# A change to a kernel

A Trainium2 kernel in Tile. Each change is traced through the code before it is run; then its result is given, and at the end why.

## The inputs

From the reference program:

~~~python
D_MODEL = 1024
BATCH = 1
SEQ = 512
DEPTH = 2
HEAD_DIM = 64
MIX_WIDTH = D_MODEL
ATT_Q_HEADS = (MIX_WIDTH // 2) // HEAD_DIM
ATT_KV_HEADS = 2
ATT_GROUP = ATT_Q_HEADS // ATT_KV_HEADS
ATT_WIDTH = ATT_Q_HEADS * HEAD_DIM
ATT_KV_WIDTH = ATT_KV_HEADS * HEAD_DIM
WINDOW = 128
BLOCK = 128
RWKV_HEADS = (MIX_WIDTH // 4) // HEAD_DIM
RWKV_WIDTH = RWKV_HEADS * HEAD_DIM
DECAY_LORA = 64
ICLR_LORA = 64
GATE_LORA = 128
RWKV_GN_EPS = 64e-5
CONV_WIDTH = MIX_WIDTH - ATT_WIDTH - RWKV_WIDTH
CONV_K = 3
ATT_PROJ_WIDTH = ATT_WIDTH + 2 * ATT_KV_WIDTH
RWKV_SIZES = (RWKV_WIDTH, RWKV_WIDTH, RWKV_WIDTH, DECAY_LORA, ICLR_LORA, GATE_LORA)
RWKV_PROJ_WIDTH = 3 * RWKV_WIDTH + DECAY_LORA + ICLR_LORA + GATE_LORA
CONV_PROJ_WIDTH = 3 * CONV_WIDTH
PROJ_WIDTH = ATT_PROJ_WIDTH + RWKV_PROJ_WIDTH + CONV_PROJ_WIDTH
D_FF = 2816
N_MOD = 9
EPS = 1e-6
GRID_W = 64
CTX_LEN = 256
D_MIX = D_MODEL
MLSTM_HEADS = 4
MLSTM_WIDTH = D_MIX // 2
MLSTM_HD = MLSTM_WIDTH // MLSTM_HEADS
def setup_inputs(seed=0):
    out = dict(first_inputs(seed))
    for name, value in second_inputs(seed + 1).items():
        if name != "x":
            out[name + "_2"] = value
    return out
def setup_inputs(seed=0):
    import zlib
    import numpy as np
    out = dict(_drawn_inputs(seed))
    spreads = {}
    factors = {'att_q_gain': 5.88,
     'att_k_gain': 6.168,
     'att_sinks': 10.823,
     'rwkv_w_w2': 8.0,
     'rwkv_a0': 2.925,
     'rwkv_a_w2': 3.176,
     'rwkv_gn_w': 2.806,
     'rwkv_gn_b': 8.0,
     'g_mlstm_norm_2': 12.375,
     'b_dw_2': 8.0,
     'g_conv_ln_2': 12.567,
     'b_conv_ln_2': 33.431,
     'g_post_mix_2': 2.802,
     'g_pre_mlp_2': 2.76,
     'g_post_mlp_2': 2.88}
    for name, (base, spread) in spreads.items():
        noise = np.random.default_rng([zlib.crc32(name.encode()), seed]).standard_normal(out[name].shape)
        drawn = base * np.exp(spread * noise) if base else spread * noise
        out[name] = __import__('jax').numpy.asarray(drawn.astype(out[name].dtype))
    for name, factor in factors.items():
        out[name] = (out[name] * factor).astype(out[name].dtype)
    return out
~~~

## The kernel

This version passes the check below. Parts that the changes do not touch are left out, as marked.

~~~python
import math
from contextlib import ExitStack
import numpy as np
import concourse.bass as bass
import concourse.tile as tile
from concourse import mybir
F32 = mybir.dt.float32
F32R = mybir.dt.float32r
BF16 = mybir.dt.bfloat16
I32 = mybir.dt.int32
AF = mybir.ActivationFunctionType
ALU = mybir.AluOpType
AX = mybir.AxisListType
PSUM = bass.MemoryType.PSUM
D = 1024
T = 512
# ... lines 17 to 19 left out
NH = DFF // 128
# ... lines 21 to 52 left out
def _pack(i):
# ... lines 54 to 60 left out
    for l in range(DEPTH):
# ... lines 62 to 76 left out
        bg = np.zeros((128, 1), f)
        for q in range(4):
            bg[32 * q:32 * q + 4, 0] = i["b_gate_2"][l][q]
        put(f"bg{l}", bg)
# ... lines 81 to 91 left out
    a["ada"] = np.ascontiguousarray(i["w_ada"].transpose(0, 2, 1)).reshape(DEPTH, 72, 128, D)
    a["ada2"] = np.ascontiguousarray(i["w_ada_2"].transpose(0, 2, 1)).reshape(DEPTH, 48, 128, D)
# ... lines 94 to 106 left out
    gates = np.zeros((DEPTH, D, 128), f)
# ... lines 108 to 118 left out
def _consts():
# ... lines 120 to 140 left out
    ang = 2 * np.pi * ((p[:, None] % 64) * (p[None] % 64) % 64) / 64
# ... lines 142 to 144 left out
    def dft(n):
        j = np.arange(n)
        an = 2 * np.pi * (j[:, None] * j[None] % n) / n
        half = np.concatenate([np.cos(an[:, :n // 2 + 2]), -np.sin(an[:, :n // 2])], axis=1) / math.sqrt(n)
        return np.ascontiguousarray(half.reshape(n // 128, 128, n + 2).astype(f))
    quarter = D // 4
    freq = np.exp((-math.log(10000.0) * np.arange(quarter, dtype=f) / quarter).astype(f)).astype(f)
    g = np.zeros((128, 4 * 8 + 4 * 64), f)
    for half, n, off in ((0, 8, 0), (1, 64, 32)):
        an = (freq[:, None] * np.arange(n, dtype=f)[None]).astype(f).astype(np.float64)
        tab = np.concatenate([np.sin(an), np.cos(an)], axis=0)
        g[:, off:off + 4 * n] = tab.reshape(4, 128, n).transpose(1, 0, 2).reshape(128, 4 * n)
    return {"ident": np.eye(128, dtype=f), "c1": c1, "c2": c2, "dft": dft(T), "dftc": dft(TC), "grid": g}
HA, HB = slice(0, 256), slice(256, 512)
PAD_HID = 224
PAD_HID2 = 64
PAD_C = 128
PAD_EP = 64
WPAD = 64
SHIFT = 16
# ... lines 165 to 170 stand in the diff
DEEP = 2
DMORE = 3
PAIR = 4
OFIRST = 3
YORD = (6, 7, 0, 1, 2, 3, 4, 5)
ATT_EVERY = 0.65
DENSE_EVERY = 2
CONV = 1.5
FOUR = 3.6
class MeanSq:
    def __init__(self, k, n=None):
        self.k, self.parts, self.old, self.cnt = k, {}, None, 0
        self.sum = k.one.tile([128, n], F32, name="acc", tag=f"acc{n}") if n else None
    def add(self, src, sl):
        k, nc = self.k, self.k.nc
        n = sl.stop - sl.start
        if self.sum is not None:
            done = all(c in self.parts for c in range(sl.start, sl.stop, 256))
            self.parts.update({c: None for c in range(sl.start, sl.stop, 256)})
            if not done:
                nc.scalar.activation(self.sum[:, sl], src, AF.Square)
                return
        t = k.temp(n, "sqt")
        nc.scalar.activation(t, src, AF.Square)
        if self.sum is not None:
            nc.vector.tensor_add(self.sum[:, sl], self.sum[:, sl], t)
            return
        if self.old is not None:
# ... lines 199 to 201 left out
        if self.old is not None:
            return
        for c in range(0, n, 128):
            part, j = divmod(sl.start + c, 256)
            if part not in self.parts:
                ps = k.pmx.tile([128, 512], F32, name="msq", tag="mx")[:, :4].rearrange("p (j w) -> p j w", w=2)
                nc.tensor.matmul(ps, k.onesP[0:1, 0:128], k.zeros[0:1, :], start=True, stop=False)
                self.parts[part] = [ps, 0]
            p = self.parts[part]
            p[1] += 1
            nc.tensor.matmul(p[0][:, j // 128, :], t[:, c:c + 128], k.meanc, start=False, stop=p[1] == 16 // PAIR)
    def stat(self, sl):
        if self.sum is not None:
            return self.k.stat([self.sum[:, sl]], self.k.meanc, sl.stop - sl.start, (self.k.pmx, "mx"))
        return self.parts.pop(sl.start // 256)[0]
class Norm:
    def __init__(self, k, pool, tag, hs, n, gkey, sh, sc):
# ... lines 219 to 221 left out
        self.X = None
    def __call__(self, acc, sl):
        k, nc = self.k, self.k.nc
        if self.X is None:
            new = lambda: self.pool.tile([128, self.n], F32R, name="xn", tag=self.tag)
            self.X = [(new(), new()) for _ in range(8)]
        n = sl.stop - sl.start
        rs = k.rms_scale(acc, sl)
        for j in range(8):
            t = k.temp(n, "nt")
            g, b = self.gs[:, j:j + 1], self.sh[:, j:j + 1]
            nc.vector.scalar_tensor_tensor(t, self.hs[j][:, sl], g, rs, ALU.mult, ALU.mult)
            hi, lo = self.X[j]
            nc.scalar.activation(hi[:, sl], t, AF.Identity, bias=b)
            nc.vector.scalar_tensor_tensor(lo[:, sl], t, b, hi[:, sl].bitcast(F32), ALU.add, ALU.subtract)
class Kernel:
    def __init__(self, ctx, tc, a):
        self.ctx, self.tc, self.nc, self.a = ctx, tc, tc.nc, a
        nc = self.nc
        pool = lambda name, bufs, **k: ctx.enter_context(tc.tile_pool(name=name, bufs=bufs, **k))
# ... lines 242 to 244 left out
        self.bg = []
        self.one = pool("one", 1)
        self.wraw = pool("wraw", 2)
        self.whp = pool("whp", 4)
        self.wlp = pool("wlp", 4)
        self.modp = pool("modp", 2)
        self.small = pool("small", 4)
        self.tmp = pool("tmp", 3)
        self.xp = pool("xp", 16)
        o = self.one
# ... lines 255 to 260 left out
        nc.vector.memset(self.meanc, 1.0 / D)
# ... lines 262 to 264 left out
    def line_up(self, st, name, n):
        if n:
            st.enter_context(self.tc.tile_pool(name=name, bufs=1)).tile([128, n // 4], F32, name=name, tag=name)
# ... lines 268 to 270 left out
    def temp(self, n, name):
        if n > 256:
            return self.tmp.tile([128, T], F32, name=name, tag="nt")[:, :n]
        if self.more is not None and name != "nt":
            return self.more[0].tile([128, 256], F32, name=name, tag=name, bufs=self.more[1])[:, :n]
        return self.tmp.tile([128, 256], F32, name=name, tag="n2", bufs=3)[:, :n]
    def cond_rows(self, pool, i, after=None):
        nc = self.nc
        out = pool.tile([128, D], F32, name=f"cb{i}", tag=f"cb{i // 2}", bufs=1)
        nc.sync.dma_start(out, self.a["cvec"][i:i + 1, :].to_broadcast([128, D]))
        zero = 0.0
        if after is not None:
            zero = self.small.tile([128, 1], F32, name="zero", tag="zero")
            nc.vector.tensor_scalar(zero.bitcast(I32), after[:, 0:1].bitcast(I32), 0, None, ALU.bitwise_and)
        nc.scalar.activation(out, out, AF.Silu, bias=zero)
        return out
    def ada_piece(self, pool, src, b0, key, j0, cbs, names):
        nc = self.nc
        outs = [self.modp.tile([128, 8], F32, name=n, tag=n) for n in names]
        def step(j):
            raw = pool.tile([128, D], F32, name="adar", tag="adar", bufs=self.adab)
            nc.sync.dma_start(raw, src[b0 + j])
            for cb, ot in zip(cbs, outs):
                junk = pool.tile([128, D], BF16, name="adaj", tag="adaj", bufs=1)
                nc.vector.tensor_tensor_reduce(junk, raw, cb, 1.0, 0.0, ALU.mult, ALU.add, ot[:, j:j + 1])
# ... lines 296 to 298 left out
        self.bg += [lambda j=j: step(j) for j in range(8)]
        return outs
    def spare(self, n=None):
        for _ in range(len(self.bg) if n is None else min(n, len(self.bg))):
            if self.mark is None:
                self.bg.pop(0)()
            else:
                with self.tc.issue_after(self.mark):
                    self.bg.pop(0)()
    def ada1(self, pool, todo, after=None):
        cb = self.cond_rows(pool, 0, after)
        for l, i in todo:
            self.mods[l, i] = self.ada_piece(pool, self.a["ada"][l], 8 * i, f"b_ada{l}", 8 * i, [cb], [f"mod{i}"])[0]
    def ada2(self, pool, l, after=None):
        cbs = [self.cond_rows(pool, 1, after), self.cond_rows(pool, 2, after)]
        for i in (1, 0, 2, 3, 4, 5):
            k = 2 if l == 0 or i < 2 else 1
            self.mods2[l, i] = self.ada_piece(pool, self.a["ada2"][l], 8 * i, f"b_ada2{l}", 8 * i, cbs[:k],
                                              [f"mod{i}", f"modc{i}"][:k])
    def loadw(self, src, pool=None, seg=False):
        nc = self.nc
        srcs = src if isinstance(src, list) else [src]
        raw = self.wraw.tile([128, 1024], F32, name="raw", tag="raw")
        n = 0
        for x in srcs:
            w = x.shape[1]
            nc.sync.dma_start(raw[:, n:n + w], x)
            n += w
        o = SHIFT if seg else 0
        wh = (pool or self.whp).tile([128, 1024 + WPAD], F32R, name="wh", tag="wh")[:, o:o + 1024]
        wl = (pool or self.wlp).tile([128, 1024 + WPAD], F32R, name="wl", tag="wl")[:, o:o + 1024]
        nc.scalar.copy(wh[:, :n], raw[:, :n])
        nc.vector.tensor_sub(wl[:, :n], raw[:, :n], wh[:, :n].bitcast(F32))
        return wh, wl
# ... lines 333 to 348 stand in the diff
            if parts and parts[-1][0] == g[0] and parts[-1][2].stop == g[2].start:
                parts[-1] = (g[0], g[1], slice(parts[-1][2].start, g[2].stop))
            else:
                parts.append(g)
        np_ = len(panels)
        w = panels[0].shape[1]
        two = w <= 512 and np_ % 2 == 0
        if two:
            tail *= 2
        tail = min(tail, np_ - head)
        groups = [(list(range(head)), segs)] if head else []
        groups += [([p, p + 1] if two else [p], parts) for p in range(head, np_ - tail, 1 + two)]
        if tail:
            groups.append((list(range(np_ - tail, np_)), segs))
        for gi, (ps_, sg) in enumerate(groups):
            seg = all(q[2].stop - q[2].start == 256 for q in sg)
            if two:
                W = [x for p in ps_[::2] for t in [self.loadw([panels[p], panels[p + 1]], seg=seg)] for x in ((t, 0), (t, w))]
            else:
                W = [(self.loadw(panels[p], extra if i >= 4 else None, seg), 0) for i, p in enumerate(ps_)]
            side = self.side if head and gi == 0 else 1
            for key, X, sl in sg:
                for c in range(0, len(ps_), side):
                    todo = []
                    for i, (p, (wt, off)) in enumerate(list(zip(ps_, W))[c:c + side]):
                        use = side > 1 or self.ring and gi == len(groups) - 1
                        pool, tag = self.alt if use and self.turn % 4 >= 2 else (self.pmm, "mm") if key == "x" else (self.pmc, "mc")
                        self.turn += 1
                        ps = pool.tile([128, 512], F32, name=tag, tag=tag)[:, :sl.stop - sl.start]
                        todo.append((p, ps, self.mm3_steps(ps, wt, X, sl, off)))
                    for _ in X:
                        for _, _, g in todo:
                            next(g)
                    for p, ps, g in todo:
                        next(g, None)
                        consume(p, key, sl, ps)
                if done and tail and gi == len(groups) - 1:
                    done(key, sl)
            self.spare(1)
    def split(self, hi, lo, src):
        self.nc.scalar.copy(hi, src)
        self.mark = self.nc.vector.tensor_sub(lo, src, hi.bitcast(F32)).ins
    def split_new(self, pool, src, tag, n=T, **k):
        hi = pool.tile([128, n], F32R, name=tag + "h", tag=tag, **k)
        lo = pool.tile([128, n], F32R, name=tag + "l", tag=tag, **k)
        self.split(hi, lo, src)
        return hi, lo
    def scratch(self, name):
        if self.own is None:
# ... lines 398 to 413 left out
    def stat(self, srcs, sel, n, pp):
        nc = self.nc
        nt = n // 128
        w = sel.shape[-1]
        pool, tag = pp
        ps = pool.tile([128, 512], F32, name="stat", tag=tag)[:, :nt * w].rearrange("p (j w) -> p j w", w=w)
        for j in range(nt):
            for k, s in enumerate(srcs):
                nc.tensor.matmul(ps[:, j, :], s[:, j * 128:(j + 1) * 128], sel, start=k == 0, stop=k == len(srcs) - 1)
        return ps
    def spread(self, rs, n, w, pp, wp=None, wb=2):
        nc = self.nc
        pool, tag = pp
        ps = pool.tile([128, 512], F32, name="spr", tag=tag)[:, :n]
        for j in range(n // 128):
            if w == 1:
                lhs = rs[:, j:j + 1].to_broadcast([128, 128])
            else:
                lhs = wp.tile([128, 128], F32, name="wide", tag="wide", bufs=wb)
                nc.vector.tensor_copy(lhs.rearrange("p (w e) -> p w e", w=w),
                                      rs[:, j * w:(j + 1) * w].unsqueeze(2).to_broadcast([128, w, 128 // w]))
            nc.tensor.matmul(ps[:, j * 128:(j + 1) * 128], lhs, self.ident, start=True, stop=True)
        return ps
    def rms_scale(self, acc, sl):
        nc = self.nc
        n = sl.stop - sl.start
        st = acc.stat(sl)
        v = self.scratch("rsv")[:, :n // 128]
        nc.vector.tensor_scalar(v, st[:, :, 0], EPS, None, ALU.add)
        return self.spread(self.rsqrt(v), n, 1, (self.pmx, "mx"))
    def group_rsqrt(self, sq, n, pp, mul, eps):
        st = self.stat([sq], self.c1[:, CI_HS:CI_HS + 2], n, pp)
        v = self.scratch("rsv")[:, :n // 64]
        st = st.rearrange("p j w -> p (j w)")
        if eps is None:
            self.nc.vector.tensor_scalar(v, st, mul, None, ALU.max)
        else:
            self.nc.vector.tensor_scalar(v, st, mul, eps, ALU.mult, ALU.add)
        return self.rsqrt(v)
    def sigmoid(self, dst, src, bias=0.0):
        nc = self.nc
        nc.scalar.activation(dst, src, AF.Tanh, bias=bias, scale=0.5)
        nc.vector.tensor_scalar(dst, dst, 0.5, 0.5, ALU.mult, ALU.add)
    def ffn(self, l, which, norm, gt, nxt, ada=()):
        nc, tc, a = self.nc, self.tc, self.a
# ... lines 459 to 479 stand in the diff
                        sg = sgs.pop((j, sl.start))
                        nc.vector.tensor_mul(sg, sg, ps)
                        self.split(hid[j][0][:, sl], hid[j][1][:, sl], sg)
                panels = [q for j in range(k0, k0 + kc) for q in (wi[j], wi[NH + j])]
                skip = 0
                if pi == 0:
# ... lines 486 to 497 stand in the diff
                    if last:
                        acc.add(self.h[m][:, sl], sl)
                if last:
                    ep = st.enter_context(tc.tile_pool(name="ep1", bufs=max(1, FTAIL - 4)))
                    self.more = (st.enter_context(tc.tile_pool(name="more1", bufs=1)), 4)
                self.sweep([wo[m][:, k0 * 128:(k0 + kc) * 128] for m in range(8)],
                           [("x", hid, HA), ("x", hid, HB)], down, tail=FTAIL if last else 0,
                           done=(lambda key, sl: follow(acc, sl)) if last else None, extra=ep if last else None)
                self.more = None
                k0 += kc
        return follow
    def opening(self, hp, adap, panels, up):
        nc, tc, a = self.nc, self.tc, self.a
        M = self.mods
# ... lines 512 to 518 stand in the diff
            nc.sync.dma_start(self.cols[:, :first], a["cols"][:, :first])
            cb = adap.tile([128, D], F32, name="cb0", tag="cb0")
            for j in range(2):
                t = slice(512 * j, 512 * j + 512)
                ps = self.pmy.tile([128, 512], F32, name="cbp", tag="my")
                nc.tensor.matmul(ps, self.onesP[0:1, 0:128], row[:, t], start=True, stop=True)
                nc.scalar.activation(cb[:, t], ps, AF.Silu)
            ms = MeanSq(self, T)
# ... lines 527 to 533 stand in the diff
            acc = [p.tile([128, 512], F32, name="op", tag=t) for p, t in pools]
            nc.scalar.copy(rs, self.rms_scale(ms, slice(0, T)))
            def product(k, p):
                s = slice(k * 128, (k + 1) * 128)
                (wh, wl), (xh, xl) = W[p], X[k]
                nc.tensor.matmul(acc[p], wl[:, s], xh, start=k == 0, stop=False)
                nc.tensor.matmul(acc[p], wh[:, s], xl, start=False, stop=False)
                nc.tensor.matmul(acc[p], wh[:, s], xh, start=False, stop=k == 7)
# ... lines 542 to 550 stand in the diff
            def block(j):
                jj = slice(j, j + 1)
                t = self.temp(T, "nt")
                nc.vector.scalar_tensor_tensor(t, self.h[j], gs[:, jj], rs, ALU.mult, ALU.mult)
                hi, lo = (self.xp.tile([128, T], F32R, name="xn", tag="x") for _ in range(2))
                nc.scalar.activation(hi, t, AF.Identity, bias=sh[:, jj])
                nc.vector.scalar_tensor_tensor(lo, t, sh[:, jj], hi.bitcast(F32), ALU.add, ALU.subtract)
                X.append((hi, lo))
                for p in range(min(j, n6)):
                    product(j, p)
                if j < n6:
                    for k in range(j + 1):
                        product(k, j)
            mod(0)
            for j in range(8):
                if j < n6:
                    W.append(self.loadw(panels[j], wp if j >= 4 else None))
# ... lines 568 to 571 left out
            for p in range(n6):
                up(p, "x", slice(0, T), acc[p])
            nc.sync.dma_start(self.c1, a["c1"])
            M[0, 2] = self.ada_piece(adap, a["ada"][0], 16, "b_ada0", 16, [cb], ["mod2"])[0]
        return X
    def attention(self, l, ap, qkv, Z):
        nc = self.nc
        pp = (self.pmy, "my")
        kn, v = qkv[4], qkv[5]
        hr = [slice(0, 64), slice(64, 128)]
        def scales(z):
            sq = self.tmp.tile([128, T], F32, name="asq", tag="nt")
# ... lines 584 to 595 left out
        pv = self.pmy.tile([128, 512], F32, name="pvt", tag="my")
# ... lines 597 to 599 left out
        nc.scalar.copy(vt.rearrange("p j e -> p (j e)"), pv)
# ... lines 601 to 605 left out
        def scores(q, qs, j, tp):
            ps = [self.pmy.tile([128, 2, 256], F32, name="sc", tag="my") for _ in hr]
            s = ap.tile([128, 2, 2, 256], F32, name="s", tag="s", bufs=2)
            mx = ap.tile([128, 2, 2], F32, name="amx", tag="amx", bufs=3)
            for i in range(2):
                qt = 2 * tp + i
                k0 = max(qt - 1, 0) * 128
                for g, rows in enumerate(hr):
                    nc.tensor.matmul(ps[g][:, i, (0 if qt else 128):], q[rows, qt * 128:(qt + 1) * 128],
                                     kn[rows, k0:(qt + 1) * 128], start=True, stop=True)
            if tp == 0:
                nc.vector.memset(s[:, 0, :, 0:128], -BIG)
            for g in range(2):
                if tp == 0:
# ... lines 620 to 623 left out
            nc.vector.tensor_reduce(mx, s, AX.X, ALU.max)
            sc = qs[:, 2 * tp:2 * tp + 2, :]
            ns = nsink[:, j].unsqueeze(1).to_broadcast([128, 2, 2])
            nm = ap.tile([128, 2, 2], F32, name="anm", tag="anm", bufs=3)
            nc.vector.tensor_mul(nm, mx, sc)
            nc.vector.scalar_tensor_tensor(nm, nm, -1.0, ns, ALU.mult, ALU.min)
            sm = ap.tile([128, 2, 2, 2], F32, name="asm", tag="asm", bufs=3)
            for i in range(2):
                for g in range(2):
                    nc.scalar.activation(s[:, i, g], s[:, i, g], AF.Exp, bias=nm[:, i, g:g + 1],
                                         scale=sc[:, i, g:g + 1], accum_out=sm[:, 0, i, g:g + 1])
            nc.vector.tensor_sub(sm[:, 1], nm, ns)
# ... lines 636 to 642 left out
        def turned(s, tp):
            out = []
            lo = 0 if tp else 128
            for g in range(2):
                pt = self.pmy.tile([128, 2, 2, 128], F32, name="pt", tag="my")
                for i in range(2):
                    for b in range(2):
                        if 2 * tp + i or b:
                            nc.tensor.transpose(pt[:, i, b, :], s[:, i, g, b * 128:(b + 1) * 128], self.ident)
                ptt = ap.tile([128, 2, 2, 128], F32, name="ptt", tag="ptt", bufs=3)
                nc.scalar.copy(flat(ptt)[:, lo:], flat(pt)[:, lo:])
                out.append(ptt)
            return out
        def values(ptt, po, tp):
            for i in range(2):
                qt = 2 * tp + i
                bs = [1] if qt == 0 else [0, 1]
                for n_, b in enumerate(bs):
                    for g, rows in enumerate(hr):
                        nc.tensor.matmul(po[rows, qt * 128:(qt + 1) * 128], vt[:, qt - 1 + b, rows],
# ... lines 663 to 665 left out
        for j in range(4):
            while qkv[j] is None:
# ... lines 668 to 690 left out
    def rwkv_lora(self, l, rp):
# ... lines 692 to 694 left out
        self.half = rp.tile([128, 4], F32, name="half", tag="half")
# ... lines 696 to 717 left out
    def rwkv_group(self, l, rp, P, p, hf):
        nc = self.nc
        N = 256
        lora, half = self.lora, self.half
# ... lines 722 to 726 left out
        ps = lambda nm: self.pmx.tile([128, 512], F32, name=nm, tag="mx")[:, :N]
        pc = slice(p * 128, (p + 1) * 128)
# ... lines 729 to 746 left out
        pa = ps("pa")
        nc.tensor.matmul(pa, lora[64:128, pc], wa[64:128, :], start=True, stop=True)
        al = tl("al")
        self.sigmoid(al, pa, bias=half[:, 2 + p:3 + p])
# ... lines 751 to 771 left out
        pb = ps("pb")
        nc.tensor.matmul(pb, bd, al, start=True, stop=True)
# ... lines 774 to 795 left out
    def rwkv_chunks(self, rp, p, RAV, BKB, ep, yp):
# ... lines 797 to 810 left out
        for hd in range(2):
            pb = self.pmx.tile([128, 4, 128], F32, name="pbk", tag="mx")
# ... lines 813 to 873 left out
        for i, c in enumerate(cs):
            for hd in range(2):
                nc.tensor.matmul(pS[hr[hd], i, :], GT[:, hd, i, 2, :], GT[:, hd, i, 3, :], start=i == 0, stop=False,
                                 skip_group_check=True)
        for i, c in enumerate(cs):
            for hd in range(2):
                if prev[c] is not None:
                    nc.tensor.matmul(pS[hr[hd], i, :], Gm[hr[hd], i, :], prev[c][hr[hd], :], start=False, stop=i == 3,
                                     skip_group_check=True)
            nc.scalar.mul(SS[:, c, :], pS[:, i, :], ep[:, c, 64:65])
            yield
        py = self.pmx.tile([128, 4, 64], F32, name="py", tag="mx")
        new = [True, True]
        for i, c in enumerate(cs):
            for hd in range(2):
                if prev[c] is not None:
                    nc.tensor.matmul(py[hr[hd], i, :], prev[c][hr[hd], :], Rp[hr[hd], i, :], start=new[hd], stop=False,
                                     skip_group_check=True)
                    new[hd] = False
        for i, c in enumerate(cs):
            for hd in range(2):
                nc.tensor.matmul(py[hr[hd], i, :], GT[:, hd, i, 3, :], GT[:, hd, i, 0, :], start=False, stop=i == 3,
                                 skip_group_check=True)
        nc.scalar.copy(yp.rearrange("p (c t) -> p c t", t=64), py)
    @staticmethod
    def mesh(parts):
        parts = [[g, n, 0.0] for g, n in parts]
        while parts:
            for p in list(parts):
                p[2] += p[1]
                while p[2] >= 1:
# ... lines 905 to 911 left out
    def weave(self, parts):
        for _ in self.mesh(parts):
            pass
    def mix1(self, l, norm, gt, nxt):
# ... lines 916 to 920 left out
        X = norm.X
        segs = [("x", X, HA), ("x", X, HB)]
        with ExitStack() as st:
            rp = st.enter_context(tc.tile_pool(name="rp", bufs=1))
            ap = st.enter_context(tc.tile_pool(name="ap", bufs=1))
            self.side, self.ring = 2, False
            self.rwkv_lora(l, rp)
            P = [rp.tile([128, T], F32, name=f"rin{j}", tag=f"rin{j}") for j in range(8)]
            last = rp.tile([128, 8], F32, name="last", tag="last")
            def take(order):
                def f(p, key, sl, ps):
                    j = order[p]
                    self.shift(l, P[j], ps, j, sl, last[:, j:j + 1])
                return f
            order = [6, 7, 2, 0, 4, 3, 1, 5]
            self.sweep([wi[6 + j] for j in order], segs, take(order), head=GRP)
            Zr, qkv, Z = {}, [None] * 6, [None] * 4
            us, cv = {}, {}
            def conv(b, k, ps):
                if k == 0:
                    u = us[b] = self.tmp.tile([128, T], F32, name="cu", tag="nt")
                    nc.scalar.copy(u, ps)
# ... lines 943 to 952 left out
            def att(j, ps):
# ... lines 954 to 959 left out
                nc.scalar.copy(t, ps)
                qkv[j] = t
            def dense():
                todo = [(j, lambda ps, j=j: att(j, ps)) for j in (4, 5, 0, 1, 2, 3)]
                todo += [(14 + 2 * (1, 2, 0)[k] + b, lambda ps, b=b, k=k: conv(b, k, ps)) for b in range(2) for k in range(3)]
                for j, use in todo:
                    W = self.loadw(wi[j])
                    ps = self.pmm.tile([128, 512], F32, name="mm", tag="mm")
                    yield from self.mm3_steps(ps, W, X, slice(0, T))
                    use(ps)
            def heads(p):
                for hf in range(2):
                    Zr[hf, p] = yield from self.rwkv_group(l, rp, P, p, hf)
                    yield
            def attend():
                while qkv[0] is None:
# ... lines 976 to 979 left out
            def product(W, Zs, m, sl, use):
                ps = self.pmm.tile([128, 512], F32, name="mm", tag="mm")[:, :sl.stop - sl.start]
                yield from self.mm3_steps(ps, W[m // 2], Zs, sl, (m % 2) * 512)
                use(m, "x", sl, ps)
            def rest():
                yield from dense()
                cs = [self.split_new(self.xp, cv[b], "x") for b in range(2)]
                W = [self.loadw(wo[1, z], seg=True) for z in range(4)]
                rs = [tuple(self.xp.tile([128, T], F32R, name="xr", tag="x") for _ in range(2)) for _ in range(2)]
                for hf, sl in enumerate((HA, HB)):
                    for p in range(2):
                        while (hf, p) not in Zr:
                            yield
                        self.split(rs[p][0][:, sl], rs[p][1][:, sl], Zr[hf, p])
                    for m in range(8):
                        yield from product(W, rs + cs, m, sl, out)
            self.weave([(heads(0), 1), (heads(1), 1), (attend(), ATT_EVERY), (rest(), DENSE_EVERY)])
            follow = nxt()
            W = [self.loadw(wo[0, z], seg=True) for z in range(4)]
            for sl in (HA, HB):
                for m in range(8):
                    for _ in product(W, Z, m, sl, out):
                        pass
                    acc.add(self.h[m][:, sl], sl)
                follow(acc, sl)
        return follow
    def block1(self):
        nc, a = self.nc, self.a
        with ExitStack() as st:
            self.psum(st, pmm=2, pmx=3, pmy=3)
# ... lines 1010 to 1016 stand in the diff
            for l in range(DEPTH):
                more = [lambda *z, l=l: self.ada1(z[0], [(l, i) for i in (4, 3, 5, 7, 6, 8)], z[1])]
                n = self.ffn(l, 1, follow, lambda: M[l, 2], mk("g_mix", l, 3), ada=more)
                n = self.mix1(l, n, M[l, 5], mk("g_ffn2", l, 6))
                if l + 1 < DEPTH:
                    more = [lambda *z, l=l: self.ada1(z[0], [(l + 1, i) for i in (1, 0, 2)], z[1])]
                    nx = mk("g_ffn1", l + 1, 0)
                else:
                    more = [lambda *z: self.ada2(z[0], 0, z[1])]
                    nx = self.enter2
                follow = self.ffn(l, 2, n, lambda: M[l, 8], nx, ada=more)
        return follow
    def psum(self, st, **bufs):
        for k, n in bufs.items():
            setattr(self, k, st.enter_context(self.tc.tile_pool(name=k, bufs=n, space=PSUM)))
    def gates(self, mp, ps, bias, n, m0, gM):
        nc = self.nc
        nt = n // 128
        tl = lambda nm, tag: mp.tile([128, T], F32, name=nm, tag=tag, bufs=2)[:, :n]
        G, A, F = tl("gG", "q512"), tl("gA", "k512"), tl("gF", "V512")
        RT = mp.tile([128, T], F32, name="gR", tag="qE", bufs=2)[:, :n]
        nc.scalar.activation(G, ps, AF.Identity, bias=bias)
        nc.scalar.activation(A, G, AF.Abs)
        nc.scalar.activation(A, A, AF.Exp, scale=-1.0)
        nc.scalar.activation(A, A, AF.Ln, bias=1.0)
        nc.vector.scalar_tensor_tensor(A, G, 0.0, A, ALU.min, ALU.subtract)
        nc.gpsimd.memset(RT, 0.0)
        M = gM[:, :n]
        for r, step in ((0, 1), (64, -1)):
            a, b = slice(r, r + 4), slice(r + 32, r + 36)
            nc.vector.tensor_tensor_scan(F[a, ::step], self.onesP[b, 0:1].to_broadcast([4, n]), A[b, ::step],
                                         0.0, ALU.mult, ALU.add)
            nc.vector.tensor_sub(RT[a], G[a], F[a])
            nc.vector.tensor_tensor_scan(M[a, ::step], RT[a, ::step], RT[a, ::step],
                                         0.0 if m0 is None else m0[a, :], ALU.max, ALU.max)
            nc.vector.scalar_tensor_tensor(RT[b], F[a], -1.0, M[a], ALU.mult, ALU.subtract)
        yield
        pt = self.pmx.tile([128, 512], F32, name="gT", tag="mx")[:, :n].rearrange("p (j e) -> p j e", e=128)
# ... lines 1055 to 1057 left out
        gc = mp.tile([128, nt, 4, 4], F32, name=tag, tag=tag)
        for j in range(nt):
            nc.vector.tensor_copy(gc[:, j], pt[:, j, :].rearrange("p (q e) -> p q e", e=32)[:, :, 0:4])
        em = mp.tile([128, nt, 2, 4], F32, name="em", tag=f"em{nt}")
# ... lines 1062 to 1064 left out
    def rows_spread(self, mp, src, name):
        nc = self.nc
        out = mp.tile([128, 2, 4], F32, name=name, tag=name)
        dg = mp.tile([128, 4], F32, name="dg", tag="dg", bufs=2)
        for d, r in enumerate((0, 64)):
            nc.vector.tensor_scalar(dg[r:r + 4, :], self.ident[r:r + 4, r:r + 4], src[r:r + 4, :], None, ALU.mult)
            ps = self.pmx.tile([128, 512], F32, name="rsp", tag="mx")[:, 0:4]
# ... lines 1072 to 1076 left out
        nc.scalar.activation(dst, ps, AF.Copy, scale=w[1])
        nc.vector.scalar_tensor_tensor(dst[:, 1:n], ps[:, 0:n - 1], w[0], dst[:, 1:n], ALU.mult, ALU.add)
        nc.vector.scalar_tensor_tensor(dst[:, 0:n - 1], ps[:, 1:n], w[2], dst[:, 0:n - 1], ALU.mult, ALU.add)
    def state(self, mp, k, V1, ws, hd, n):
        nc = self.nc
        nt = n // 128
        pt = self.pmx.tile([128, 512], F32, name="kT", tag="mx")[:, :n].rearrange("p (j e) -> p j e", e=128)
        for j in range(nt):
            nc.tensor.transpose(pt[:, j, :], k[:, j * 128:(j + 1) * 128], self.ident)
        kw = mp.tile([128, 2, nt, 128], F32, name="kw", tag="kw")
        for d in range(2):
            for j in range(nt):
                nc.vector.tensor_scalar(kw[:, d, j, :], pt[:, j, :], ws[:, j, d, hd:hd + 1], None, ALU.mult)
        ps = self.pmx.tile([128, 512], F32, name="psC", tag="mx")[:, 0:260].rearrange("p (d e) -> p d e", d=2)
        for d in range(2):
            for j in range(nt):
                nc.tensor.matmul(ps[:, d, :], kw[:, d, j, :], V1[:, j, :], start=j == 0, stop=j == nt - 1)
        CT = mp.tile([128, 2, 130], F32, name="CT", tag="CT")
        nc.vector.tensor_copy(CT, ps)
        return CT
    def mlstm_head(self, mp, hd, q, k, V1, M, gt, state, sig, gcol, n):
        nc = self.nc
        nt = n // 128
        _, _, gc, em = gt
        Es, qE = [], []
        for d, r in enumerate((0, 64) if n == T else (32, 96)):
            mb = self.pmx.tile([128, 512], F32, name="mb", tag="mx")[:, :n]
# ... lines 1104 to 1106 left out
            dm = self.tmp.tile([128, T], F32, name="dm", tag="nt")[:, :n].rearrange("p (j e) -> p j e", e=128)
            nc.vector.tensor_add(dm, mb.rearrange("p (j e) -> p j e", e=128), tri.unsqueeze(1).to_broadcast([128, nt, 128]))
            E = mp.tile([128, 1280], F32, name="E", tag="big", bufs=4)
            spans, off = [], 0
            for j in range(nt):
                bias = gc[:, j, 2 * d, hd:hd + 1]
                w = (nt - j if d == 0 else j + 1) * 128
                e = E[:, off:off + w]
                off += w
                spans.append(e)
# ... lines 1117 to 1121 left out
            Es.append(spans)
            if state is not None:
                CT, m0b = state
                x = mp.tile([128, T], F32, name="qE", tag="qE", bufs=2)[:, :n]
                nc.scalar.activation(x, mb, AF.Exp, bias=m0b[:, d, hd:hd + 1], scale=-1.0)
                nc.vector.tensor_mul(x, x, q)
                qE.append(x)
            yield
        for j in range(nt):
            ps = self.pmx.tile([128, 512], F32, name="pS", tag="mx")[:, :n]
# ... lines 1132 to 1160 left out
        rs = self.rsqrt(v)
# ... lines 1162 to 1183 left out
        st = self.stat(sq, self.onesP[:, 0:2], n, (self.pmx, "mx"))
# ... lines 1185 to 1193 left out
    def fourier(self, mp, zs, tab, n, both):
        nc = self.nc
        nt = n // 128
        cs = self.c2[:, CJ_DF:CJ_DF + 256]
        for z in zs:
            big = lambda nm: mp.tile([128, 1280], F32R, name=nm, tag="big", bufs=4)[:, 0:1024].rearrange("p (j e) -> p j e", j=4)
            hi, lo = big("GHh"), big("GHl")
# ... lines 1201 to 1221 left out
    def mix2(self, l, NX, NC, gx, gc, nxt):
# ... lines 1223 to 1229 left out
        SZ = {"x": T, "c": TC}
        keys = ["c", "x"] if need else ["x"]
        with ExitStack() as st:
            mst = st.enter_context(ExitStack())
            up = mst.enter_context(tc.tile_pool(name="up", bufs=1))
            mp = mst.enter_context(tc.tile_pool(name="mp", bufs=1))
            self.side, self.ring = 1, False
            Y = {k: [self.yp.tile([128, SZ[k]], F32, name=f"y{k}{j}", tag=f"y{k}{j}") for j in range(8)] for k in keys}
            U = {k: [up.tile([128, SZ[k] + 30], F32, name=f"cu{k}{b}", tag=f"cu{k}{b}") for b in range(2)] for k in keys}
# ... lines 1239 to 1257 left out
            bg = self.col(f"bg{l}")
# ... lines 1259 to 1273 left out
            ws = mp.tile([128, 2, 2, 4], F32, name="ws", tag="ws")
# ... lines 1275 to 1280 left out
            G = {"c": gC, "x": between(self.gates(mp, pg["x"], bg, T, m0[:, 0:1], gM), 1)}
# ... lines 1282 to 1284 left out
            hi = mp.tile([128, 1280], F32R, name="gMh", tag="big", bufs=4)[:, :T]
# ... lines 1286 to 1288 left out
            kc = self.small.tile([128, 12], F32, name="kc", tag="kc", bufs=2)
            nc.vector.tensor_scalar(kc, self.col(f"qkc{l}", 12, 12), 128 ** -0.5, None, ALU.mult)
            def project(hd):
                K, V, Q = {}, {}, {}
# ... lines 1293 to 1314 left out
                CT = self.state(mp, K["c"], V["c"], ws, hd, TC)
# ... lines 1316 to 1321 left out
            def head(hd, K, V, Q, CT):
# ... lines 1323 to 1326 left out
            def steps(panel, consume):
                W = self.loadw(panel)
# ... lines 1329 to 1362 left out
            ep = st.enter_context(tc.tile_pool(name="ep", bufs=max(1, MTAIL - 4)))
# ... lines 1364 to 1367 left out
    def post(self, l, what, O, po, gx, gc, follow):
        nc = self.nc
        G, acc = {}, {}
        for key, gate in (("x", gx), ("c", gc)):
            if gate is not None:
                G[key] = self.small.tile([128, 8], F32, name="gg", tag="gg")
                nc.vector.tensor_mul(G[key], gate, self.col(f"g_post_{what}{l}", 0, 8))
                acc[key] = MeanSq(self)
        def f(key, sl):
            hs = self.h if key == "x" else self.cx
            n = sl.stop - sl.start
            rs = self.rms_scale(po[key], sl)
# ... lines 1380 to 1390 left out
    def mlp2(self, l, NX, NC, gx, gc, nxt, ada=()):
        nc, tc, a = self.nc, self.tc, self.a
        w1, w2 = a["m1"][l], a["m2"][l]
        with ExitStack() as st:
            need = gc is not None
            SZ = {"x": T, "c": TC} if need else {"x": T}
            pieces = (4,) * 8 if need else (8, 8, 8, 8)
            self.line_up(st, "hpad3", PAD_HID2)
            hp = st.enter_context(tc.tile_pool(name="hp3", bufs=2 * pieces[0]))
            sst = st.enter_context(ExitStack())
            adap = sst.enter_context(tc.tile_pool(name="adap2", bufs=1)) if ada else None
            eh = None if need else st.enter_context(tc.tile_pool(name="ep3", bufs=max(1, HLAST - 4)))
            self.side, self.ring = 1, False
            segs = [("x", NX.X, HA), ("x", NX.X, HB)] + ([("c", NC.X, HA)] if need else [])
            O = {k: [self.yp.tile([128, n], F32, name=f"o{k}{m}", tag=f"y{k}{m}") for m in range(8)] for k, n in SZ.items()}
            po = {k: MeanSq(self, SZ[k]) for k in SZ}
            k0 = 0
            for pi, kc in enumerate(pieces):
                last = pi == len(pieces) - 1
                o = {"x": 0, "c": 3 * SHIFT}
                hid = {k: [tuple(hp.tile([128, n + (64 if o[k] else 0)], F32R, name="hid", tag=f"hid{k}")[:, o[k]:o[k] + n]
                                 for _ in range(2)) for _ in range(kc)] for k, n in SZ.items()}
                def up(p, key, sl, ps):
                    t = self.tmp.tile([128, T], F32, name="hr", tag="nt")[:, :sl.stop - sl.start]
                    nc.scalar.activation(t, ps, AF.Relu)
                    nc.scalar.activation(t, t, AF.Square)
                    hi, lo = hid[key][p]
                    self.split(hi[:, sl], lo[:, sl], t)
# ... lines 1419 to 1434 left out
                if deep:
                    sst.close()
                    ep = st.enter_context(tc.tile_pool(name="ep2", bufs=deep))
                    self.more = (st.enter_context(tc.tile_pool(name="more2", bufs=1)), DMORE)
                    n0 = kc - deep
                    W = [(self.loadw(w1[k0 + n0 + i], ep, True), 0) for i in range(deep)]
# ... lines 1441 to 1470 left out
    def block2(self, NX):
        nc, a, m = self.nc, self.a, self.mods2
        with ExitStack() as st:
# ... lines 1474 to 1478 left out
            self.yp = st.enter_context(self.tc.tile_pool(name="yp2", bufs=1))
# ... lines 1480 to 1490 left out
            NC = nc_("g_pre_mix", 0, 0)
# ... lines 1492 to 1517 left out
~~~

## The check

Each version is built for the chip and then run in the instruction-level simulator with its race detector on. The run must end, and the outputs must be finite and agree with the reference within bounds. A version can fail by a data race, a semaphore race, a deadlock, NaN or inf, wrong values, a read of memory that it has not written, or a refusal by the build. The simulator fills memory that was never written with NaN and refuses most reads of bytes that still belong to an earlier tile. Tile gives a tile its slot at its first write; tiles of one tag take their slots in the order in which the code first writes them, while other ready work may be reordered; a deadlock over slots is found when the kernel is built.

## Change 1, to the kernel above

~~~diff
--- before.py
+++ after.py
@@ -165,6 +165,11 @@
 OPEN = 5
 GRP = 4
 HLAST = 6
+PIECES = "NNNSS", "SNSSN", "SNSSN", "SNSSNSS"
+SGB = 4
+PAD_Z = 64
+PAD_T = 192
+ZB = 8
 FTAIL = 7
 MTAIL = 8
 MORE = 3
@@ -333,16 +338,85 @@
     def mm3(self, *a, **k):
         for _ in self.mm3_steps(*a, **k):
             pass
-    def mm3_steps(self, ps, W, X, sl, off=0):
+    def mm3_steps(self, ps, W, X, sl, off=0, start=True, **kw):
         nc = self.nc
         wh, wl = W
         n = len(X)
         for k, (xh, xl) in enumerate(X):
             s = slice(off + k * 128, off + (k + 1) * 128)
-            nc.tensor.matmul(ps, wl[:, s], xh[:, sl], start=k == 0, stop=False)
-            nc.tensor.matmul(ps, wh[:, s], xl[:, sl], start=False, stop=False)
-            nc.tensor.matmul(ps, wh[:, s], xh[:, sl], start=False, stop=k == n - 1)
+            nc.tensor.matmul(ps, wl[:, s], xh[:, sl], start=start and k == 0, stop=False, **kw)
+            nc.tensor.matmul(ps, wh[:, s], xl[:, sl], start=False, stop=False, **kw)
+            nc.tensor.matmul(ps, wh[:, s], xh[:, sl], start=False, stop=k == n - 1, **kw)
             yield
+    def seven_sums(self, pool, X):
+        nc = self.nc
+        out = []
+        for j in range(4):
+            q = [self.tmp.tile([128, T], F32, name="qt", tag="nt") for _ in range(2)]
+            for z, (hi, lo) in zip(q, (X[j], X[j + 4])):
+                nc.vector.tensor_add(z, hi.bitcast(F32), lo.bitcast(F32))
+            t = self.wraw.tile([128, 1024], F32, name="raw", tag="raw")
+            t1, t2, t3, t4 = (t[:, 256 * i:256 * i + 256] for i in range(4))
+            nc.vector.tensor_sub(t1, q[0][:, HB], q[0][:, HA])
+            nc.vector.tensor_sub(t2, q[1][:, HB], t1)
+            nc.vector.tensor_sub(t3, q[1][:, HB], q[0][:, HB])
+            nc.vector.tensor_sub(t4, q[1][:, HA], t2)
+            out.append(self.split_new(pool, t, "tz", 1024, bufs=8))
+        return out
+    def seven(self, zp, up_, gsrc, usrc, X, TX, sg, uu, use):
+        nc = self.nc
+        H1, H2 = slice(0, 512), slice(512, 1024)
+        g = self.wraw.tile([128, 1024], F32, name="raw", tag="raw")
+        nc.sync.dma_start(g, gsrc)
+        u = up_.tile([128, 1024], F32, name="ru", tag="ru", bufs=1)
+        nc.sync.dma_start(u, usrc)
+        o = slice(SHIFT, SHIFT + 1024)
+        G, S = ([p.tile([128, 1024 + WPAD], F32R, name=n, tag=n)[:, o] for p, n in ((self.whp, "wh"), (self.wlp, "wl"))]
+                for _ in range(2))
+        half = lambda: self.tmp.tile([128, T], F32, name="ws", tag="nt")
+        def zsplit(src):
+            hi, lo = (zp.tile([128, 512], F32R, name="wz", tag="wz", bufs=ZB) for _ in range(2))
+            nc.scalar.copy(hi, src)
+            nc.vector.tensor_sub(lo, src, hi.bitcast(F32))
+            return hi, lo
+        nc.scalar.copy(G[0], g)
+        nc.vector.tensor_sub(G[1], g, G[0].bitcast(F32))
+        s1, s2 = half(), half()
+        nc.vector.tensor_add(s1, u[:, H1], u[:, H2])
+        nc.vector.tensor_sub(s2, s1, g[:, H1])
+        for z, h in ((s2, H2), (s1, H1)):
+            nc.scalar.copy(S[0][:, h], z)
+            nc.vector.tensor_sub(S[1][:, h], z, S[0][:, h].bitcast(F32))
+        s3 = half()
+        nc.vector.tensor_sub(s3, g[:, H1], u[:, H1])
+        S3 = zsplit(s3)
+        A22 = zsplit(u[:, H2])
+        s4 = half()
+        nc.vector.tensor_sub(s4, g[:, H2], s2)
+        S4 = zsplit(s4)
+        bank = lambda pool, tag: pool.tile([128, 512], F32, name=tag, tag=tag)[:, :256]
+        pa, pb = bank(self.pmm, "mm"), bank(self.pmx, "mx")
+        part = lambda i: slice(256 * i, 256 * i + 256)
+        prod = lambda ps, W, Y, sl, off=0, start=True: self.mm3(ps, W, Y, sl, off, start, skip_group_check=True)
+        U = self.tmp.tile([128, 256], F32, name="U", tag="n2", bufs=3)
+        prod(pa, G, X[:4], HA)
+        nc.scalar.copy(U, pa)
+        prod(pb, S, TX, part(1), 512)
+        nc.vector.tensor_add(U, U, pb)
+        pc = bank(self.pmy, "my")
+        prod(pc, S3, TX, part(2))
+        nc.vector.tensor_add(uu[:, HB], U, pc)
+        pd = bank(self.pmy, "my")
+        prod(pd, S, TX, part(0))
+        nc.vector.tensor_add(uu[:, HB], uu[:, HB], pd)
+        prod(pa, G, X[4:], HA, 512, False)
+        nc.scalar.activation(sg[:, HA], pa, AF.Silu)
+        prod(pc, A22, TX, part(3), 0, False)
+        nc.vector.tensor_add(uu[:, HA], U, pc)
+        prod(pd, S4, X[4:], HB, 0, False)
+        nc.vector.tensor_add(sg[:, HB], U, pd)
+        nc.scalar.activation(sg[:, HB], sg[:, HB], AF.Silu)
+        use()
     def sweep(self, panels, segs, consume, head=0, tail=0, done=None, extra=None):
         parts = []
         for g in segs:
@@ -459,21 +533,22 @@
         wi, wo = a[f"f{which}i"][l], a[f"f{which}o"][l]
         with ExitStack() as st:
             self.line_up(st, "hpad", PAD_HID)
-            hp = st.enter_context(tc.tile_pool(name="hp", bufs=16))
+            hp = st.enter_context(tc.tile_pool(name="hp", bufs=2 * max(map(len, PIECES))))
             adap = st.enter_context(tc.tile_pool(name="adap", bufs=1))
             self.side, self.ring = 2, True
             hg = self.small.tile([128, 8], F32, name="hg", tag="hg")
             acc = MeanSq(self, T)
-            k0 = 0
-            pieces = (8, 7, 7)
-            for pi, kc in enumerate(pieces):
-                last = pi == len(pieces) - 1
+            k0, TX = 0, None
+            sst = st.enter_context(ExitStack())
+            for pi, kinds in enumerate(PIECES):
+                kc = len(kinds)
+                last = pi == len(PIECES) - 1
                 hid = [tuple(hp.tile([128, T], F32R, name="hid", tag="hid") for _ in range(2)) for _ in range(kc)]
                 sgs = {}
                 def up(p, key, sl, ps):
                     j, n = p // 2, sl.stop - sl.start
                     if p % 2 == 0:
-                        sg = hp.tile([128, T], F32, name="sg", tag="sg", bufs=3)[:, :n]
+                        sg = hp.tile([128, T], F32, name="sg", tag="sg", bufs=SGB)[:, :n]
                         nc.scalar.activation(sg, ps, AF.Silu)
                         sgs[j, sl.start] = sg
                     else:
@@ -486,12 +561,36 @@
                     X = norm.X if norm else self.opening(hp, adap, panels, up)
                     skip = 0 if norm else OPEN
                     self.bg.append(lambda: [f(adap, hid[1][0][:, HB]) for f in ada])
-                self.sweep(panels[skip:], [("x", X, HA), ("x", X, HB)], lambda p, *z: up(p + skip, *z),
-                           head=0 if pi or skip else GRP)
+                segs = [("x", X, HA), ("x", X, HB)]
+                j = 0
+                while j < kc:
+                    if kinds[j] == "S":
+                        sg, uu = (hp.tile([128, T], F32, name="sg", tag="sg", bufs=SGB) for _ in range(2))
+                        def use():
+                            nc.vector.tensor_mul(sg, sg, uu)
+                            self.split(*hid[j], sg)
+                        self.seven(zp, rp, panels[2 * j], panels[2 * j + 1], X, TX, sg, uu, use)
+                        self.spare(2 if pi == 0 and norm is None else 1 if pi in (1, 2) else j % 2)
+                        j += 1
+                        continue
+                    e = min([z for z in range(j, kc) if kinds[z] == "S"] or [kc])
+                    p0 = max(2 * j, skip)
+                    self.sweep(panels[p0:2 * e], segs, lambda p, *z: up(p + p0, *z), head=0 if p0 or pi else GRP)
+                    j = e
+                    if pi == 0 and TX is None:
+                        self.line_up(sst, "zpad", PAD_Z)
+                        zp = sst.enter_context(tc.tile_pool(name="zp", bufs=1))
+                        self.line_up(sst, "tpad", PAD_T)
+                        tp = sst.enter_context(tc.tile_pool(name="tp", bufs=1))
+                        rp = sst.enter_context(tc.tile_pool(name="rup", bufs=1))
+                        TX = self.seven_sums(tp, X)
                 if last:
                     self.spare()
+                    sst.close()
                     follow = nxt()
                 if pi == 0:
+                    if norm is None:
+                        self.spare(len(self.bg) - 1)
                     nc.vector.tensor_scalar(hg, gt(), 1.0, 0.5, ALU.add, ALU.mult)
                 def down(m, key, sl, ps):
                     nc.vector.scalar_tensor_tensor(self.h[m][:, sl], ps, hg[:, m:m + 1], self.h[m][:, sl], ALU.mult, ALU.add)
@@ -512,7 +611,8 @@
         n6 = OPEN
         with ExitStack() as st:
             wp = st.enter_context(tc.tile_pool(name="w6", bufs=n6 - 4))
-            one = lambda nm: adap.tile([128, 8], F32, name=nm, tag=nm)
+            mp = st.enter_context(tc.tile_pool(name="mod0", bufs=1))
+            one = lambda nm: mp.tile([128, 8], F32, name=nm, tag=nm)
             first = _OFF["b_ada0"][0] + 72
             row = adap.tile([1, D], F32, name="crow", tag="crow")
             nc.sync.dma_start(row, a["cvec"][0:1, :])
@@ -527,7 +627,7 @@
             for j in range(8):
                 nc.sync.dma_start(self.h[j], a["x"][j])
                 ms.add(self.h[j], slice(0, T))
-            rs = hp.tile([128, T], F32, name="rs0", tag="sg", bufs=3)
+            rs = hp.tile([128, T], F32, name="rs0", tag="sg", bufs=SGB)
             sc, sh, gs = one("sc0"), one("sh0"), one("gs0")
             X, W = [], []
             pools = [(self.pmm, "mm")] * 2 + [(self.pmy, "my")] * 3
@@ -542,9 +642,9 @@
             def mod(j):
                 jj = slice(j, j + 1)
                 for o, i in ((sc, 1), (sh, 0)):
-                    raw = adap.tile([128, D], F32, name="adar", tag="adar", bufs=self.adab)
+                    raw = mp.tile([128, D], F32, name="adar", tag="adar", bufs=4)
                     nc.sync.dma_start(raw, a["ada"][0][8 * i + j])
-                    junk = adap.tile([128, D], BF16, name="adaj", tag="adaj", bufs=1)
+                    junk = mp.tile([128, D], BF16, name="adaj", tag="adaj", bufs=1)
                     nc.vector.tensor_tensor_reduce(junk, raw, cb, 1.0, 0.0, ALU.mult, ALU.add, o[:, jj])
                     nc.vector.tensor_scalar(o[:, jj], o[:, jj], self.col("b_ada0", 8 * i + j), float(i), ALU.add, ALU.add)
                 nc.vector.tensor_mul(gs[:, jj], sc[:, jj], self.col("g_ffn10", j))
@@ -1010,7 +1110,7 @@
             self.alt = self.pmy, "my"
             one1 = st.enter_context(self.tc.tile_pool(name="one1", bufs=1))
             self.c1 = one1.tile([128, CI_END], F32, name="c1", tag="c1")
-            self.mods, self.mods2, self.adab = {}, {}, 4
+            self.mods, self.mods2, self.adab = {}, {}, 2
             M = self.mods
             follow = None
             mk = lambda g, l, i: lambda: Norm(self, self.xp, "x", self.h, T, f"{g}{l}", M[l, i], M[l, i + 1])
~~~

### Trace

1. Hunks, in order.
   - Constants: `PIECES`, `SGB = 4`, `PAD_Z`, `PAD_T`, `ZB = 8`.
   - `mm3_steps` gains `start` and `**kw`. New `seven_sums` uses tags `nt`, `raw`, `tz`. New `seven` uses `raw`, `ru`, `wh`, `wl`, `ws` under tag `nt`, `wz`, `n2`, and PSUM `mm`, `mx`, `my`.
   - `ffn`: `hid` slots 16 to 14, `sg` slots 3 to 4, four pieces in place of three, pools on `sst`, and new `spare` calls.
   - `opening`: `sc0`, `sh0`, `gs0`, `adar`, `adaj` move to pool `mod0`. `adab` goes from 4 to 2.

2. Do the pieces cover every panel pair? The lengths are 5, 5, 5, 7, which sum to 22, and NH = 2816/128 = 22. `k0 += kc` gives 0, 5, 10, 15. The longest piece needs 14 `hid` tiles, and 2 * 7 = 14.

3. Is the seven-product algebra right? Let A11, A12 be the halves of `g` and A21, A22 those of `u`. B11, B12 are `X[:4]` on HA, HB; B21, B22 are `X[4:]`.
   - The sums are t1 = B12-B11, t2 = B22-t1, t3 = B22-B12, t4 = B21-t2, and s1 = A21+A22, s2 = s1-A11, s3 = A11-A21, s4 = A12-s2.
   - U = A11·B11 + s2·t2. `S` holds s2 in H2, and the call passes offset 512 with `part(1)`, which agrees.
   - `uu[:, HB]` = U + s3·t3 + s1·t1, the lower right block. `uu[:, HA]` = U + s3·t3 + A22·t4, the lower left, since t4 carries the opposite sign of the usual fourth sum.
   - `sg[:, HA]` = A11·B11 + A12·B21. `sg[:, HB]` = U + s1·t1 + s4·B22. All four blocks come out right, with SiLU on the gate rows only.

4. Do resumed sums survive? `pa`, `pc` and `pd` each close a group, are read, then go on with `start=False`. The Trainium skill's PSUM page says such a matmul adds where the written bit is set, and that ScalarE and VectorE accesses do not change the bits. Each tile owns its bank, so no other `start=True` clears it: `pa` is in `mm`, `pb` in `mx`, `pc` and `pd` in `my`. The read before each resumption is an access Tile records, so the later PE write waits. Every vector add has just one PSUM input.

5. Argument path: `self.mm3(ps, W, Y, sl, off, start, skip_group_check=True)` reaches `mm3_steps(ps, W, X, sl, off=0, start=True, **kw)` in the right positions. With four pairs, k runs 0 to 3, stop falls at k = 3, and weights at offset 512 end at 1024. For S3, A22 and S4 the offset is 0 and the tile is 512 wide. `part(3)` ends at 1024, the width of a `tz` tile. Old callers pass no `start`, so they are unchanged.

6. Slots inside `seven`. Tag `nt` has three: s1, s2, s3, then s4 needs s1's slot. The last reads of s1 are the split into `S[..][:, H1]`, issued before s4, so it frees. `wz` takes 6 of 8. The next call's third `wz` waits for S3, whose last reader is the `pc` product already issued. `raw` takes one of 2, `ru` its only slot, `wh` and `wl` two of 4 each. `tz` gets 4 * 2 = 8 tiles in 8 slots. No wait points forward in program order.

7. `sg`: an S unit holds two of 4 and `use()` frees both after the split. In the opening, `rs0` takes one; its last reader is block 7, before the first `up`. Panel 4 leaves its gate in `sgs[2, 0]`. The sweep then runs `panels[5:6]`, whose merged segment starts at 0, so `sgs.pop((2, 0))` finds it. With a norm the first sweep takes panels 0 to 5, a head group of 4 and two singles, and the pairs match.

8. The deferred lambda reads `hid[1][0][:, HB]` through the name `hid`, which each piece rebinds. Could it run in piece 1, before `hid[1]` is written? Without a norm `bg` holds 8 `mod2` steps and the lambda. The one-group sweep runs 1, the two S units run 2 each, leaving 4. `spare(len(self.bg) - 1)` runs 3, so `mod2` is complete before `gt()` reads it. The lambda then runs after the first group of piece 0's down sweep, while `hid` is still piece 0's and written. With a norm it runs after the head group, once panels 2 and 3 have written both halves of `hid[1]`.

9. Remaining background: 6 * 8 = 48 steps for the first call. `self.spare()` in the last piece drains the rest before `nxt()` looks up `M`. Old `cb0` readers are all issued before the new `cb0` is written. `adar` with 2 slots holds one tile per step.

10. Pool lifetimes: `w6` and `mod0` close with `opening`, after every block and product. `zp`, `tp`, `rup` open afterwards on `sst` and close in the last piece after its last S unit, before `ep1` opens. `TX` is made in piece 0 before any S, since every call starts with NNN.

11. Space is the open doubt. New: `wz` 16384, `tz` 32768, `ru` 4096, pads 256. Given back: `hp` 2048 and `adar` 8192. The parts visible in the first `ffn`:
   - h 16384, wraw 8192, wh and wl 34816, tmp 9216, xp 32768
   - hp 36864, adap 18432, zp 16384, tp 32768, rup 4096
   - acc 2048, pads 480

   These sum to 212448. The Trainium skill's SBUF page gives about 208 KiB usable, or 212992, with 224 KiB physically active. Identity, constants and columns come on top, so a 208 KiB bound would be passed. The allocation setup is left out.

12. Does the passing code show which bound holds? If `mlp2` at layer 0 runs with `adap2`, the shared pools 84992, h 16384, context rows 8192, `yp` 24576, NC 16384, `hp3` 26624, `adap2` 18432 and sums 3072 reach 198656 before constants. That settles nothing. The refusal remains possible, not shown.

13. Operand legality: F32R halves are written by `scalar.copy` and `tensor_sub` before any matmul reads them. All vector pairs start at partition 0, so the two-input quadrant hang does not apply.

14. Weighing: algebra, slot order, resumed banks and background order all close. The riskiest new access is the lambda's read of `hid[1]`, closed by `self.spare(len(self.bg) - 1)` followed by piece 0's down sweep. A build refusal for SBUF space is the main remaining danger. The forecast is a pass.

Verdict before the run: it passes the check (chance of passing: 73 in 100).

### Result

The version passed the check. It also gave the right result on a Trainium2 chip.

## Why change 1 passed

A near version read memory that it had not written, or went out of bounds:

~~~text
RuntimeError: Attempt to read data for sbuf tensor mod2_510 (id: 123) accessed memory that's partially uninitialized
~~~

From that version to this one:

~~~diff
--- before.py
+++ after.py
@@ -571,5 +571,5 @@
                             self.split(*hid[j], sg)
                         self.seven(zp, rp, panels[2 * j], panels[2 * j + 1], X, TX, sg, uu, use)
-                        self.spare(j % 2)
+                        self.spare(2 if pi == 0 and norm is None else 1 if pi in (1, 2) else j % 2)
                         j += 1
                         continue
@@ -590,4 +590,6 @@
                     follow = nxt()
                 if pi == 0:
+                    if norm is None:
+                        self.spare(len(self.bg) - 1)
                     nc.vector.tensor_scalar(hg, gt(), 1.0, 0.5, ALU.add, ALU.mult)
                 def down(m, key, sl, ps):
~~~

The place that could most easily break is the count of background steps in the first `ffn`. `opening` queues eight `mod2` steps, one column each; the lambda is queued ninth. `gt()` then reads all eight columns for `hg`, a read that needs its producers issued earlier in the code.

In the kernel before the change, piece 0 swept `panels[5:16]`: eleven groups, one `self.spare(1)` each, so all nine entries ran before `gt()`. With `PIECES` starting at "NNNSS" only `panels[5:6]` is swept, which runs one step.

In this version the two S units run two steps each, so five are done. `self.spare(len(self.bg) - 1)` runs three more and leaves only the lambda. `mod2` is then whole.

The near version had `self.spare(j % 2)`: j = 3 ran one step, j = 4 none, and no drain followed. Two of eight columns were written when `gt()` read the tile, and the message says `mod2_510` is "partially uninitialized". Either way the drain alone would have sufficed for `mod2`: it runs whatever is left except the lambda. The rule is the checker's refusal of unwritten bytes, from the message; the counts come from the code.

The trace in hindsight. The forecast was right. Step 8 decided it: one step, then four, then three, so "`mod2` is complete before `gt()` reads it".

Step 14 is false in naming "the lambda's read of `hid[1]`, closed by `self.spare(len(self.bg) - 1)`". That line closes the `mod2` read. Without it four entries would remain, and the eight groups of piece 0's down sweep would still run the lambda while `hid` is piece 0's.

The result settles step 11's doubt: its 212448 bytes recount correctly, `ident` adds 512, and the `mod` columns push the sum past 212992, yet the build accepted it. So the builder did not hold to the page's figure of about 208 KiB. That step rested on a left-out allocation setup.

To carry over. When an edit shortens a loop whose trips also drain deferred work, count the deferred steps run before the first read of their result, on the path with the fewest trips.
